# A change to a kernel

A Trainium2 kernel in raw Bass for eight cores. Each change is traced through the code before it is run; then its result is given, and at the end why.

## The inputs

From the reference program:

~~~python
D_MODEL = 1024
BATCH = 8
SEQ = 4096
DEPTH = 2
CHUNK = 64
EPS = 1e-6
SSD_HEADS = 16
SSD_HEAD_DIM = 64
SSD_INNER = SSD_HEADS * SSD_HEAD_DIM
SSD_GROUPS = 2
HEADS_PER_GROUP = SSD_HEADS // SSD_GROUPS
SSD_STATE = 128
SSD_CONV = 4
SSD_CONV_DIM = SSD_INNER + 2 * SSD_GROUPS * SSD_STATE
ATT_HEADS = 8
ATT_QK_DIM = 64
ATT_V_DIM = 2 * ATT_QK_DIM
ATT_QK_WIDTH = ATT_HEADS * 2 * ATT_QK_DIM
ATT_V_WIDTH = ATT_HEADS * ATT_V_DIM
ROPE_THETA = 500000.0
ROPE_DIM = ATT_QK_DIM // 4
Q_BLOCK = 128
N_BRANCHES = 2
IN_COLS = SSD_INNER + SSD_CONV_DIM + SSD_HEADS + 2 * ATT_QK_WIDTH + ATT_V_WIDTH + N_BRANCHES * D_MODEL
D_FF = ((8 * D_MODEL // 3 + 127) // 128) * 128
N_EXPERTS = 8
TOP_K = 2
D_FF_EXPERT = D_FF
N_DENSE = (DEPTH + 1) // 2
N_MOE = DEPTH // 2
kernel_name = "hybrid_ssd_diffattn_moe_trunk"
def setup_inputs(seed: int = 0) -> dict:
    key = jax.random.key(seed)
    ks = jax.random.split(key, 32)
    f32 = jnp.float32
    nrm = lambda k, shape, scale: jax.random.normal(k, shape, f32) * scale
    gain = lambda k, shape: 1.0 + 0.01 * jax.random.normal(k, shape, f32)
    dt0 = jnp.exp(jax.random.uniform(ks[5], (DEPTH, SSD_HEADS), f32, math.log(1e-3), math.log(1e-1)))
    return {
        "x": nrm(ks[0], (BATCH, SEQ, D_MODEL), 1.0),
        "norm_mix_w": gain(ks[1], (DEPTH, D_MODEL)),
        "w_in": nrm(ks[2], (DEPTH, D_MODEL, IN_COLS), D_MODEL ** -0.5),
        "conv_w": nrm(ks[3], (DEPTH, SSD_CONV, SSD_CONV_DIM), SSD_CONV ** -0.5),
        "conv_b": nrm(ks[4], (DEPTH, SSD_CONV_DIM), 0.01),
        "dt_bias": dt0 + jnp.log(-jnp.expm1(-dt0)),
        "a_log": jnp.log(jax.random.uniform(ks[6], (DEPTH, SSD_HEADS), f32, 1.0, 16.0)),
        "d_skip": gain(ks[7], (DEPTH, SSD_HEADS)),
        "ssd_norm_w": gain(ks[8], (DEPTH, SSD_INNER)),
        "q_norm_w": gain(ks[9], (DEPTH, ATT_QK_DIM)),
        "k_norm_w": gain(ks[10], (DEPTH, ATT_QK_DIM)),
        "lambda_q1": nrm(ks[11], (DEPTH, ATT_QK_DIM), 0.1),
        "lambda_k1": nrm(ks[12], (DEPTH, ATT_QK_DIM), 0.1),
        "lambda_q2": nrm(ks[13], (DEPTH, ATT_QK_DIM), 0.1),
        "lambda_k2": nrm(ks[14], (DEPTH, ATT_QK_DIM), 0.1),
        "subln_w": gain(ks[15], (DEPTH, ATT_V_DIM)),
        "gate_b": nrm(ks[16], (DEPTH, N_BRANCHES, D_MODEL), 0.01),
        "w_br_ssd": nrm(ks[17], (DEPTH, SSD_INNER, D_MODEL), SSD_INNER ** -0.5),
        "w_br_att": nrm(ks[18], (DEPTH, ATT_V_WIDTH, D_MODEL), ATT_V_WIDTH ** -0.5),
        "w_out": nrm(ks[19], (DEPTH, D_MODEL, D_MODEL), D_MODEL ** -0.5),
        "norm_ffn_w": gain(ks[20], (DEPTH, D_MODEL)),
        "ffn_w_gate": nrm(ks[21], (N_DENSE, D_MODEL, D_FF), D_MODEL ** -0.5),
        "ffn_w_up": nrm(ks[22], (N_DENSE, D_MODEL, D_FF), D_MODEL ** -0.5),
        "ffn_w_down": nrm(ks[23], (N_DENSE, D_FF, D_MODEL), D_FF ** -0.5),
        "router_w": nrm(ks[24], (N_MOE, D_MODEL, N_EXPERTS), D_MODEL ** -0.5),
        "moe_w_gate": nrm(ks[25], (N_MOE, N_EXPERTS, D_MODEL, D_FF_EXPERT), D_MODEL ** -0.5),
        "moe_w_up": nrm(ks[26], (N_MOE, N_EXPERTS, D_MODEL, D_FF_EXPERT), D_MODEL ** -0.5),
        "moe_w_down": nrm(ks[27], (N_MOE, N_EXPERTS, D_FF_EXPERT, D_MODEL), D_FF_EXPERT ** -0.5),
    }
~~~

## The kernel

This version passes the check below. Parts that the changes do not touch are left out, as marked.

~~~python
import math
import numpy as np
import ml_dtypes
import concourse.bass as bass
import concourse.mybir as mybir
from concourse.bass_utils import run_bass_kernel_spmd
from contextlib import ExitStack
F32 = mybir.dt.float32
BF16 = mybir.dt.bfloat16
AF = mybir.ActivationFunctionType
ALU = mybir.AluOpType
AX = mybir.AxisListType
D = 1024
IN_COLS = 7696
DFF = 2816
NFF = DFF // 128
NEXP = 8
EPS = 1e-6
O_Z, O_XBC, O_DT, O_Q, O_K, O_V, O_GS, O_GA = 0, 1024, 2560, 2576, 3600, 4624, 5648, 6672
class Sem:
    def __init__(self, h, name, is_dma):
        self.h, self.name, self.is_dma, self.total = h, name, is_dma, 0
class Buf:
    def __init__(self, name):
        self.name = name
        self.w = {}
        self.r = {}
        self.dsem = None
        self.dram = False
class Eng:
    def __init__(self, fw, name, eng, sem, self_sync):
        self.fw, self.name, self.e, self.sem, self.self_sync = fw, name, eng, sem, self_sync
        self.waited = {}
    def _wait(self, deps):
        for s, v in deps.items():
            if s is self.sem and not self.self_sync:
                continue
            if s.is_dma:
                v = s.total
            if self.waited.get(s, 0) >= v:
                continue
            self.e.wait_ge(s.h, v)
            self.waited[s] = v
            self.fw.n_waits += 1
    @staticmethod
    def _deps(reads, writes):
        deps = {}
        for b in reads:
            for s, v in b.w.items():
                if deps.get(s, 0) < v:
                    deps[s] = v
        for b in writes:
            for d in (b.w, b.r):
                for s, v in d.items():
                    if deps.get(s, 0) < v:
                        deps[s] = v
        return deps
    def op(self, fn, reads=(), writes=()):
        self._wait(self._deps(reads, writes))
        ins = fn()
        self.sem.total += 1
        ins.then_inc(self.sem.h, 1)
        tok = self.sem.total
        for b in reads:
            b.r[self.sem] = tok
        for b in writes:
            b.w = {self.sem: tok}
            b.r = {}
        self.fw.n_ins += 1
        return ins
    def dma(self, out_ap, in_ap, reads=(), writes=(), own=None, **kw):
        (dst,) = writes
        self._wait(self._deps(reads, writes))
        if own.dsem is None:
            own.dsem = self.fw.take_dma_sem()
        s = own.dsem
        ins = self.e.dma_start(out=out_ap, in_=in_ap, **kw)
        s.total += 16
        ins.then_inc(s.h, 16)
        for b in reads:
            b.r[s] = s.total
        if dst.dram:
            dst.w[s] = s.total
        else:
            if list(dst.w.keys()) == [s]:
                dst.w[s] = s.total
            else:
                dst.w = {s: s.total}
            dst.r = {}
        self.fw.n_dma += 1
        return ins
class FW:
    def __init__(self, nc, n_dma_sems=64):
# ... lines 94 to 98 left out
        for i in range(n_dma_sems):
            s = Sem(self.stack.enter_context(nc.semaphore(f"dq{i}")), f"dq{i}", True)
            self._free_dma.append(s)
            self._sems.append(s)
        def mk(name, eng, self_sync):
            s = Sem(self.stack.enter_context(nc.semaphore(f"e_{name}")), name, False)
            self._sems.append(s)
            return Eng(self, name, eng, s, self_sync)
# ... lines 107 to 110 left out
        self.sp = mk("sp", nc.sync, False)
        self.engs = (self.pe, self.act, self.dve, self.pool, self.sp)
    def take_dma_sem(self):
        return self._free_dma.pop()
    def release(self, bufs):
        for b in bufs:
            if b.dsem is not None:
                self._free_dma.insert(0, b.dsem)
                b.dsem = None
    def barrier(self):
        allv = {s: s.total for s in self._sems if s.total}
        for e in self.engs:
            e._wait(allv)
def host_consts(S):
    j = np.arange(128)
    same = (j[:, None] // 64) == (j[None, :] // 64)
    V = (same & (j[:, None] <= j[None, :])).astype(np.float32)
    U = (same & (j[:, None] > j[None, :])).astype(np.float32)
    OA = np.repeat((j < 64).astype(np.float32)[:, None], 128, 1)
    OB = np.repeat((j >= 64).astype(np.float32)[:, None], 128, 1)
    AD = (~((j[:, None] >= 64) & (j[None, :] < 64))).astype(np.float32)
    ID = np.eye(128, dtype=np.float32)
    ON = np.ones((128, 128), np.float32)
# ... lines 134 to 138 left out
W_SHAPES = {
# ... lines 140 to 148 left out
def build(S=4096, NL=2, debug=False, stop=None):
    NT = S // 128
    NB = S // 512
    nc = bass.Bass("TRN2", target_bir_lowering=False)
    fw = FW(nc)
    pe, act, dve, pool, sp = fw.pe, fw.act, fw.dve, fw.pool, fw.sp
    V_ = nc.vector
    A_ = nc.scalar
    G_ = nc.gpsimd
    T_ = nc.tensor
    def din(name, shape):
        return nc.dram_tensor(name, list(shape), F32, kind="ExternalInput").ap()
    I = {"x": din("x", (S, D))}
    for k, shp in W_SHAPES.items():
        I[k] = din(k, shp)
    c_masks = din("c_masks", (128, 7, 128))
    c_rope = din("c_rope", (S, 16))
    out = nc.dram_tensor("out", [S, D], F32, kind="ExternalOutput").ap()
    Bout = [Buf(f"out{t}") for t in range(NT)]
    for b_ in Bout:
        b_.dram = True
    def bsel(B, t):
        return B[t] if isinstance(B, list) else B
    Bin = Buf("in"); Bin.dram = True
    skind = "ExternalOutput" if debug else "Internal"
    def dscr(name, shape, dt):
        b = Buf(name); b.dram = True
        return nc.dram_tensor(name, list(shape), dt, kind=skind).ap(), b
    s_z, Bs_z = dscr("s_z", (S, D), BF16)
    s_q, Bs_q = dscr("s_q", (S, D), BF16)
    s_k, Bs_k = dscr("s_k", (S, D), BF16)
    s_v, Bs_v = dscr("s_v", (S, D), BF16)
    s_dt, Bs_dt = dscr("s_dt", (S, 16), F32)
    s_xbcT, Bs_xbcT = dscr("s_xbcT", (1536, S + 4), BF16)
    s_gT, Bs_gT = dscr("s_gT", (2048, S), BF16)
    s_qT, Bs_qT = dscr("s_qT", (8, 2, 128, S), BF16)
    s_kT, Bs_kT = dscr("s_kT", (8, 128, S), BF16)
    s_ysT, Bs_ysT = dscr("s_ysT", (D, S), BF16)
    s_yaT, Bs_yaT = dscr("s_yaT", (D, S), BF16)
    s_hT, Bs_hT = dscr("s_hT", (D, S), BF16)
    top = ExitStack()
    uniq = [0]
    def sbuf(st, name, shape, dt):
        uniq[0] += 1
        return st.enter_context(nc.sbuf_tensor(f"{name}_{uniq[0]}", list(shape), dt)), Buf(name)
    P = top.enter_context(nc.psum_tensor("P", [128, 8, 512], F32))
    BP = [Buf(f"P{i}") for i in range(8)]
    cm, Bcm = sbuf(top, "cm", (128, 7, 128), F32)
    cmb, Bcmb = sbuf(top, "cmb", (128, 7, 128), BF16)
    sp.dma(cm[:], c_masks[:, :, :], reads=[Bin], writes=[Bcm], own=Bcm)
    dve.op(lambda: V_.tensor_copy(out=cmb[:], in_=cm[:]), [Bcm], [Bcmb])
    Vf, Uf, OAf, OBf = cm[:, 0, :], cm[:, 1, :], cm[:, 2, :], cm[:, 3, :]
    ADb, IDb, ONb = cmb[:, 4, :], cmb[:, 5, :], cmb[:, 6, :]
    IDf = cm[:, 5, :]
    ONf = cm[:, 6, :]
    def rstd_from_ss(ss_ap, Bss, n):
        act.op(lambda: A_.activation(out=ss_ap, in_=ss_ap, func=AF.Sqrt, scale=1.0 / n, bias=EPS), [Bss], [Bss])
        dve.op(lambda: V_.reciprocal(out=ss_ap, in_=ss_ap), [Bss], [Bss])
    def norm_T(st, src, Bsrc, xT, BxT, tag, hook=None):
        NSL = 4
# ... lines 209 to 212 left out
        def chain(t):
# ... lines 214 to 216 left out
            yield
            act.op(lambda: A_.activation(out=jk[:], in_=x_[:], func=AF.Square, accum_out=ss_[:]), [Bx], [Bjk, Bss])
            yield
            act.op(lambda: A_.activation(out=ss_[:], in_=ss_[:], func=AF.Sqrt, scale=1.0 / D, bias=EPS), [Bss], [Bss])
            yield
            dve.op(lambda: V_.reciprocal(out=ss_[:], in_=ss_[:]), [Bss], [Bss])
            yield
            dve.op(lambda: V_.tensor_scalar(out=xn_[:], in0=x_[:], scalar1=ss_[:, 0:1], scalar2=None, op0=ALU.mult),
# ... lines 225 to 241 left out
        for t0 in range(0, NT, NSL):
# ... lines 243 to 250 left out
    def load_w(st_bufs, slot, src_rows_ap, ncols, scale_ap, Bscale):
        (wf, Bwf), (wb, Bwb) = st_bufs[slot]
        sp.dma(wf[:, :, :ncols], src_rows_ap.rearrange("(kc p) c -> p kc c", p=128), reads=[Bin], writes=[Bwf], own=Bwf)
        if scale_ap is None:
            pool.op(lambda: G_.tensor_copy(out=wb[:, :, :ncols], in_=wf[:, :, :ncols]), [Bwf], [Bwb])
        else:
            pool.op(lambda: G_.tensor_tensor(out=wb[:, :, :ncols], in0=wf[:, :, :ncols],
                                             in1=scale_ap.unsqueeze(2).broadcast_to([128, 8, ncols]), op=ALU.mult),
                    [Bwf, Bscale], [Bwb])
        return wb, Bwb
    def col_load(st, name, src_1d, n):
        t, B = sbuf(st, name, (128, n), F32)
        sp.dma(t[:], src_1d.rearrange("(c p) -> p c", p=128), reads=[Bin], writes=[B], own=B, allow_slow_non_contiguous=True)
        return t, B
    def bc_load(st, name, src_1d, n):
        t, B = sbuf(st, name, (128, n), F32)
        sp.dma(t[:], src_1d.partition_broadcast(128), reads=[Bin], writes=[B], own=B)
        return t, B
    evac_rr = [0]
    def evac_copy(out_ap, in_ap, reads, writes):
        evac_rr[0] ^= 1
        if evac_rr[0]:
            act.op(lambda: A_.copy(out=out_ap, in_=in_ap), reads, writes)
        else:
            dve.op(lambda: V_.tensor_copy(out=out_ap, in_=in_ap), reads, writes)
    wrot = [0, 0]
    def cast_load(wfs, src3, nk, ncols, scale_ap, Bscale, dst_ap, Bdst):
        wf, Bwf = wfs[wrot[0] % len(wfs)]
        wrot[0] += 1
        sp.dma(wf[:, :nk, :ncols], src3, reads=[Bin], writes=[Bwf], own=Bwf)
        if scale_ap is None:
            pool.op(lambda: G_.tensor_copy(out=dst_ap, in_=wf[:, :nk, :ncols]), [Bwf], [Bdst])
        else:
            pool.op(lambda: G_.tensor_tensor(out=dst_ap, in0=wf[:, :nk, :ncols],
                                             in1=scale_ap.unsqueeze(2).broadcast_to([128, nk, ncols]), op=ALU.mult),
                    [Bwf, Bscale], [Bdst])
    for L in range(NL):
        lam_init = 0.8 - 0.6 * math.exp(-0.3 * L)
        src, Bsrc = (I["x"], Bin) if L == 0 else (out, Bout)
        with ExitStack() as st:
# ... lines 291 to 314 left out
            def phaseB_gen():
                pend = load_w(wbufs, 0, I["w_in"][L][:, blocks[0][0]:blocks[0][0] + blocks[0][1]], blocks[0][1], nw[:, :], Bnw)
                for bi, (c0, ncol, kind, dst, Bd, d0) in enumerate(blocks):
# ... lines 318 to 322 left out
                    if kind in ("tok", "dt"):
                        for t in range(NT):
# ... lines 325 to 329 left out
                            if kind == "tok":
                                s_, Bs_ = stg[g % 4]
                                act.op(lambda: A_.copy(out=s_[:], in_=P[:, bank, :]), [BP[bank]], [Bs_])
                                sp.dma(dst[t * 128:(t + 1) * 128, d0:d0 + 512], s_[:], reads=[Bs_], writes=[Bd], own=Bs_)
                            else:
                                s_, Bs_ = stgf[g % 2]
                                act.op(lambda: A_.copy(out=s_[:], in_=P[:, bank, :16]), [BP[bank]], [Bs_])
                                sp.dma(dst[t * 128:(t + 1) * 128, :], s_[:], reads=[Bs_], writes=[Bd], own=Bs_)
                            stateB["g"] += 1
                            yield
                    else:
                        for cc in range(4):
                            for tb in range(NB):
                                g = stateB["g"]
                                bank = g % 4
                                for kc in range(8):
                                    pe.op(lambda: T_.matmul(P[:, bank, :], lhsT=wb[:, kc, cc * 128:(cc + 1) * 128],
                                                            rhs=xT[:, kc, tb * 512:(tb + 1) * 512], start=(kc == 0), stop=(kc == 7)),
                                          BxT[tb * 4:tb * 4 + 4] + [Bwb], [BP[bank]])
                                s_, Bs_ = stg[g % 4]
                                r0 = d0 + cc * 128
                                if kind == "xbc":
                                    act.op(lambda: A_.copy(out=s_[:], in_=P[:, bank, :]), [BP[bank]], [Bs_])
                                    sp.dma(dst[r0:r0 + 128, 4 + tb * 512:4 + (tb + 1) * 512], s_[:], reads=[Bs_], writes=[Bd], own=Bs_)
                                else:
                                    gi = r0 // 128
                                    act.op(lambda: A_.activation(out=s_[:], in_=P[:, bank, :], func=AF.Sigmoid, bias=gb[:, gi:gi + 1]),
                                           [BP[bank], Bgb], [Bs_])
                                    sp.dma(dst[r0:r0 + 128, tb * 512:(tb + 1) * 512], s_[:], reads=[Bs_], writes=[Bd], own=Bs_)
                                stateB["g"] += 1
                                yield
            rope, Brope = sbuf(st, "rope", (128, NT, 16), F32)
            sp.dma(rope[:], c_rope.rearrange("(t p) c -> p t c", p=128), reads=[Bin], writes=[Brope], own=Brope)
            wq, Bwq = bc_load(st, "wq", I["q_norm_w"][L], 64)
            wk, Bwk = bc_load(st, "wk", I["k_norm_w"][L], 64)
            dve.op(lambda: V_.tensor_scalar(out=wq[:], in0=wq[:], scalar1=0.125, scalar2=None, op0=ALU.mult), [Bwq], [Bwq])
            d1b = []
            for qi in range(2):
                d = {}
                d["xr"] = [sbuf(st, f"xr{qi}_{i}", (128, 16, 64), BF16) for i in range(2)]
                d["sq"] = sbuf(st, f"sq{qi}", (128, 16, 64), F32)
                d["s16"] = sbuf(st, f"s16{qi}", (128, 16), F32)
                d["xnf"] = sbuf(st, f"xnf{qi}", (128, 16, 64), F32)
                d["xb"] = sbuf(st, f"xb{qi}", (128, 16, 64), BF16)
                d["tmp"] = [sbuf(st, f"rt{qi}_{i}", (128, 16, 8), F32) for i in range(4)]
                d1b.append(d)
            xTs = [sbuf(st, f"xTs{i}", (128, 8, 128), BF16) for i in range(2)]
            xTq = [[sbuf(st, f"xTq{i}_{j}", (128, 8, 128), BF16) for j in range(2)] for i in range(2)]
            for i in range(2):
                for j in range(2):
                    pool.op(lambda: G_.memset(xTq[i][j][0][:], 0.0), [], [xTq[i][j][1]])
            def d1_gen(qi):
                srcd, Bsrcd, wt, Bwt, dstT, BdstT = ((s_q, Bs_q, wq, Bwq, s_qT, Bs_qT), (s_k, Bs_k, wk, Bwk, s_kT, Bs_kT))[qi]
                d = d1b[qi]
                (sq, Bsq), (s16, Bs16), (xnf, Bxnf), (xb_, Bxb_), tmp = d["sq"], d["s16"], d["xnf"], d["xb"], d["tmp"]
                for t in range(NT):
                    x_, Bx_ = d["xr"][t % 2]
                    sp.dma(x_[:].rearrange("p a b -> p (a b)"), srcd[t * 128:(t + 1) * 128, :], reads=[Bsrcd], writes=[Bx_], own=Bx_)
                    yield
                    dve.op(lambda: V_.tensor_tensor(out=sq[:], in0=x_[:], in1=x_[:], op=ALU.mult), [Bx_], [Bsq])
                    yield
                    dve.op(lambda: V_.tensor_reduce(out=s16[:], in_=sq[:], axis=AX.X, op=ALU.add), [Bsq], [Bs16])
                    yield
                    act.op(lambda: A_.activation(out=s16[:], in_=s16[:], func=AF.Sqrt, scale=1.0 / 64, bias=EPS), [Bs16], [Bs16])
                    yield
                    dve.op(lambda: V_.reciprocal(out=s16[:], in_=s16[:]), [Bs16], [Bs16])
                    yield
                    dve.op(lambda: V_.tensor_tensor(out=xnf[:], in0=x_[:], in1=s16[:].unsqueeze(2).broadcast_to([128, 16, 64]),
                                                    op=ALU.mult), [Bx_, Bs16], [Bxnf])
                    yield
                    pool.op(lambda: G_.tensor_tensor(out=xnf[:], in0=xnf[:], in1=wt[:].unsqueeze(1).broadcast_to([128, 16, 64]),
                                                     op=ALU.mult), [Bxnf, Bwt], [Bxnf])
                    yield
                    dve.op(lambda: V_.tensor_copy(out=xb_[:], in_=xnf[:]), [Bxnf], [Bxb_])
                    yield
                    cs = rope[:, t, 0:8].unsqueeze(1).broadcast_to([128, 16, 8])
                    sn = rope[:, t, 8:16].unsqueeze(1).broadcast_to([128, 16, 8])
                    r1, r2 = xnf[:, :, 0:8], xnf[:, :, 8:16]
                    for i, (a_, b_) in enumerate(((r1, cs), (r2, sn), (r2, cs), (r1, sn))):
                        dve.op(lambda: V_.tensor_tensor(out=tmp[i][0][:], in0=a_, in1=b_, op=ALU.mult), [Bxnf, Brope], [tmp[i][1]])
                        yield
                    dve.op(lambda: V_.tensor_tensor(out=xb_[:, :, 0:8], in0=tmp[0][0][:], in1=tmp[1][0][:], op=ALU.subtract),
                           [tmp[0][1], tmp[1][1]], [Bxb_])
                    yield
                    dve.op(lambda: V_.tensor_tensor(out=xb_[:, :, 8:16], in0=tmp[2][0][:], in1=tmp[3][0][:], op=ALU.add),
                           [tmp[2][1], tmp[3][1]], [Bxb_])
                    for _ in range(8):
                        yield
                    bank = 4 + 2 * qi + t % 2
                    pv = P[:, bank, :].bitcast(BF16)
                    for h in range(8):
                        pe.op(lambda: T_.transpose(out=pv[:, h * 128:(h + 1) * 128],
                                                   in_=xb_[:, 2 * h:2 * h + 2, :].rearrange("p a b -> p (a b)"), identity=IDb),
                              [Bxb_, Bcmb], [BP[bank]])
                    yield
                    pv3 = pv.rearrange("p (k t) -> p k t", k=8)
                    if qi == 0:
                        for j in range(2):
                            xq_, Bxq_ = xTq[t % 2][j]
                            evac_copy(xq_[j * 64:(j + 1) * 64], pv3[j * 64:(j + 1) * 64], [BP[bank]], [Bxq_])
                            sp.dma(s_qT[:, j].rearrange("h p s -> p h s")[:, :, t * 128:(t + 1) * 128], xq_[:], reads=[Bxq_],
                                   writes=[BdstT], own=Bxq_)
                    else:
                        xT_, BxT_ = xTs[t % 2]
                        evac_copy(xT_[:], pv3, [BP[bank]], [BxT_])
                        sp.dma(dstT.rearrange("h p s -> p h s")[:, :, t * 128:(t + 1) * 128], xT_[:], reads=[BxT_], writes=[BdstT], own=BxT_)
                    yield
            def zipper_w(pairs):
                live = [[g_, w_] for g_, w_ in pairs]
                while live:
                    for it in list(live):
                        for _ in range(it[1]):
                            try:
                                next(it[0])
                            except StopIteration:
                                live.remove(it)
                                break
            gB = phaseB_gen()
            while stateB["bi"] < 4:
                next(gB)
            zipper_w([(gB, 1), (d1_gen(0), 2), (d1_gen(1), 2)])
            fw.barrier()
            fw.release([Brope, Bwq, Bwk] + [b for _, b in d1b[0]["xr"] + d1b[1]["xr"] + xTs + xTq[0] + xTq[1]])
            fw.release(rel + [Bnw, Bgb, Bzt] + [b for (_, b) in stg] + [b for (_, b) in stgf] + [w[0][1] for w in wbufs])
        if stop == "B":
            break
        with ExitStack() as st:
            cw, Bcw = sbuf(st, "cw", (128, 4, 12), F32)
            for k in range(4):
                sp.dma(cw[:, k, :], I["conv_w"][L][k].rearrange("(c p) -> p c", p=128), reads=[Bin], writes=[Bcw], own=Bcw,
                       allow_slow_non_contiguous=True)
            cbc, Bcbc = col_load(st, "cbc", I["conv_b"][L], 12)
            cbrf, Bcbrf = sbuf(st, "cbrf", (1, 1280), F32)
            sp.dma(cbrf[:], I["conv_b"][L][0:1280].unsqueeze(0), reads=[Bin], writes=[Bcbrf], own=Bcbrf)
            cbr, Bcbr = sbuf(st, "cbr", (1, 1280), BF16)
            dve.op(lambda: V_.tensor_copy(out=cbr[:], in_=cbrf[:]), [Bcbrf], [Bcbr])
            diag, Bdiag = sbuf(st, "diag", (128, 12, 4, 128), BF16)
            for c in range(12):
                pool.op(lambda: G_.tensor_tensor(out=diag[:, c, :, :], in0=IDf.unsqueeze(1).broadcast_to([128, 4, 128]),
                                                 in1=cw[:, :, c].unsqueeze(2).broadcast_to([128, 4, 128]), op=ALU.mult),
                        [Bcm, Bcw], [Bdiag])
            dtb, Bdtb = bc_load(st, "dtb", I["dt_bias"][L], 16)
            aneg, Baneg = bc_load(st, "aneg", I["a_log"][L], 16)
            dsk, Bdsk = bc_load(st, "dsk", I["d_skip"][L], 16)
            act.op(lambda: A_.activation(out=aneg[:], in_=aneg[:], func=AF.Exp), [Baneg], [Baneg])
            dve.op(lambda: V_.tensor_scalar(out=aneg[:], in0=aneg[:], scalar1=-1.0, scalar2=None, op0=ALU.mult), [Baneg], [Baneg])
            hst, Bhst = sbuf(st, "hst", (128, 16, 64), F32)
# ... lines 477 to 491 left out
            R_, BR_ = sbuf(st, "R_", (128, 16, 128), F32)
            Es, BEs = sbuf(st, "Es", (128, 16, 128), F32)
            cbm, Bcbm = sbuf(st, "cbm", (128, 2, 128), F32)
            MT, BMT = sbuf(st, "MT", (128, 16, 128), BF16)
# ... lines 496 to 506 left out
            NS = NT * 16
# ... lines 508 to 652 left out
            def ssd_stage4(t):
                bank = 4 * ((t + 1) % 2) + 2
                pv = P[:, bank, :].bitcast(BF16)
                for kc in range(8):
                    pe.op(lambda: T_.transpose(out=pv[:, kc * 128:(kc + 1) * 128], in_=yn[:, kc * 128:(kc + 1) * 128],
                                               identity=IDb), [Byn, Bcmb], [BP[bank]])
                yT_, ByT_ = yTs[t % 2]
                evac_copy(yT_[:], pv.rearrange("p (k t) -> p k t", k=8), [BP[bank]], [ByT_])
                sp.dma(ysT_v[:, :, t * 128:(t + 1) * 128], yT_[:], reads=[ByT_], writes=[Bs_ysT], own=ByT_)
            def zipper(*gens):
                live = [g_ for g_ in gens if g_ is not None]
                while live:
                    for g_ in list(live):
                        try:
                            next(g_)
                        except StopIteration:
                            live.remove(g_)
            zipper(ssd_stage1(0))
            for t in range(NT + 1):
                zipper(ssd_stage1(t + 1) if t + 1 < NT else None,
                       ssd_stage2(t) if t < NT else None,
                       ssd_stage3(t - 1) if t >= 1 else None)
                if t >= 1:
                    ssd_stage4(t - 1)
            fw.barrier()
            fw.release([Bcw, Bcbc, Bcbrf, Bdtb, Baneg, Bdsk, BdtA] + [b for _, b in Uw + dtr + ztl + yTs])
        if stop == "C":
            break
# ... lines 681 to 684 left out
        sw8, Bsw8 = sbuf(stE, "sw8", (128, 8), F32)
        dve.op(lambda: V_.tensor_scalar(out=sw8[:], in0=sw1[:, 0:1].broadcast_to([128, 8]), scalar1=1.0 - lam_init, scalar2=None,
                                        op0=ALU.mult), [Bsw1], [Bsw8])
        Wr = [sbuf(stE, f"Wr{i}", (128, 8, 1024), BF16) for i in range(3)]
        def prefetch_E():
            for wi, (nm, sc, Bsc) in enumerate((("w_br_ssd", snw, Bsnw), ("w_br_att", sw8, Bsw8), ("w_out", None, None))):
                for hf in range(2):
                    cast_load(wfsE, I[nm][L][:, hf * 512:(hf + 1) * 512].rearrange("(k p) c -> p k c", p=128), 8, 512,
                              None if sc is None else sc[:, :], Bsc, Wr[wi][0][:, :, hf * 512:(hf + 1) * 512], Wr[wi][1])
        with ExitStack() as st:
            lv = [bc_load(st, f"lv{i}", I[n][L], 64) for i, n in enumerate(("lambda_q1", "lambda_k1", "lambda_q2", "lambda_k2"))]
            lp, Blp = sbuf(st, "lp", (128, 64), F32)
            le, Ble = sbuf(st, "le", (128, 2), F32)
            nlam, Bnlam = sbuf(st, "nlam", (128, 1), F32)
            for i in range(2):
                dve.op(lambda: V_.tensor_tensor(out=lp[:], in0=lv[2 * i][0][:], in1=lv[2 * i + 1][0][:], op=ALU.mult),
                       [lv[2 * i][1], lv[2 * i + 1][1]], [Blp])
                dve.op(lambda: V_.tensor_reduce(out=le[:, i:i + 1], in_=lp[:], axis=AX.X, op=ALU.add), [Blp], [Ble])
            act.op(lambda: A_.activation(out=le[:], in_=le[:], func=AF.Exp), [Ble], [Ble])
            dve.op(lambda: V_.tensor_tensor(out=nlam[:], in0=le[:, 1:2], in1=le[:, 0:1], op=ALU.subtract), [Ble], [Bnlam])
            dve.op(lambda: V_.tensor_scalar(out=nlam[:], in0=nlam[:], scalar1=-lam_init, scalar2=None, op0=ALU.add), [Bnlam], [Bnlam])
            QT = [sbuf(st, f"QT{i}", (128, 2, S), BF16) for i in range(2)]
            KT = [sbuf(st, f"KT{i}", (128, S), BF16) for i in range(2)]
            Vh = [sbuf(st, f"Vh{i}", (128, NT, 130), BF16) for i in range(2)]
            PT = [sbuf(st, f"PT{i}", (128, 512), BF16) for i in range(4)]
            accs = [sbuf(st, f"accs{i}", (128, 4, 386), F32) for i in range(2)]
            rs, Brs = sbuf(st, "rs", (128, 4, 2), F32)
            c1, Bc1 = sbuf(st, "c1", (128, 4), F32)
            t0, Bt0 = sbuf(st, "t0", (128, 4, 128), F32)
            t1, Bt1 = sbuf(st, "t1D", (128, 4, 128), F32)
            ssd_, Bssd = sbuf(st, "ssd", (128, 4), F32)
            yb, Byb = sbuf(st, "yb", (128, 4, 128), BF16)
            yaTs = [sbuf(st, f"yaTs{i}", (128, 512), BF16) for i in range(2)]
            for i in range(2):
                pool.op(lambda: G_.memset(Vh[i][0][:, :, 128:130], 1.0), [], [Vh[i][1]])
            LOOK = 3
            rot = {"gs": 0, "ge": 0, "pt": 0}
            def emit_scores(stp):
                h, qb, kt, j, QT_, BQT_, KT_, BKT_, Vh_, BVh_ = stp["a"]
                i = kt - 4 * qb
                qlo = 0 if i < 0 else i * 128
                sb = rot["gs"] % 4
                rot["gs"] += 1
                PT_, BPT_ = PT[rot["pt"] % 4]
                rot["pt"] += 1
                stp["pt"] = (PT_, BPT_)
                pe.op(lambda: T_.matmul(P[:, sb, qlo:512], lhsT=KT_[:, kt * 128:(kt + 1) * 128],
                                        rhs=QT_[:, j, qb * 512 + qlo:(qb + 1) * 512], start=True, stop=True),
                      [BKT_, BQT_], [BP[sb]])
                act.op(lambda: A_.activation(out=PT_[:, qlo:512], in_=P[:, sb, qlo:512], func=AF.Exp), [BP[sb]], [BPT_])
                if i >= 0:
                    pool.op(lambda: G_.tensor_tensor(out=PT_[:, qlo:qlo + 128], in0=PT_[:, qlo:qlo + 128], in1=ADb, op=ALU.mult),
                            [BPT_, Bcmb], [BPT_])
            def emit_av(stp):
                h, qb, kt, j, QT_, BQT_, KT_, BKT_, Vh_, BVh_ = stp["a"]
                i = kt - 4 * qb
                PT_, BPT_ = stp["pt"]
                for s_ in range(max(i, 0), 4):
                    first = (kt == 0 and j == 0)
                    last = (kt == 4 * qb + s_) and j == 1
                    pe.op(lambda: T_.matmul(P[:, 4 + s_, j * 256:j * 256 + 129], lhsT=PT_[:, s_ * 128:(s_ + 1) * 128],
                                            rhs=Vh_[:, kt, 0:129], start=first, stop=last, skip_group_check=True),
                          [BPT_, BVh_], [BP[4 + s_]])
                if kt == 4 * qb + 3 and j == 1:
                    emit_epi(h, qb)
            def emit_epi(h, qb):
                ac, Bac = accs[rot["ge"] % 2]
                ya_, Bya_ = yaTs[rot["ge"] % 2]
                rot["ge"] += 1
                dve.op(lambda: V_.tensor_copy(out=ac[:, :, 0:385], in_=P[:, 4:8, 0:385]), [BP[4], BP[5], BP[6], BP[7]], [Bac])
                dve.op(lambda: V_.reciprocal(out=rs[:], in_=ac[:, :, 128:385:256]), [Bac], [Brs])
                dve.op(lambda: V_.tensor_tensor(out=c1[:], in0=rs[:, :, 1], in1=nlam[:, 0:1].broadcast_to([128, 4]), op=ALU.mult),
                       [Brs, Bnlam], [Bc1])
                dve.op(lambda: V_.tensor_tensor(out=t0[:], in0=ac[:, :, 0:128], in1=rs[:, :, 0:1].broadcast_to([128, 4, 128]), op=ALU.mult),
                       [Bac, Brs], [Bt0])
                dve.op(lambda: V_.tensor_tensor(out=t1[:], in0=ac[:, :, 256:384], in1=c1[:].unsqueeze(2).broadcast_to([128, 4, 128]),
                                                op=ALU.mult), [Bac, Bc1], [Bt1])
                dve.op(lambda: V_.tensor_tensor(out=t0[:], in0=t0[:], in1=t1[:], op=ALU.add), [Bt0, Bt1], [Bt0])
                dve.op(lambda: V_.tensor_tensor(out=t1[:], in0=t0[:], in1=t0[:], op=ALU.mult), [Bt0], [Bt1])
                dve.op(lambda: V_.tensor_reduce(out=ssd_[:], in_=t1[:], axis=AX.X, op=ALU.add), [Bt1], [Bssd])
                act.op(lambda: A_.activation(out=ssd_[:], in_=ssd_[:], func=AF.Ln, scale=1.0 / 128, bias=EPS), [Bssd], [Bssd])
                act.op(lambda: A_.activation(out=ssd_[:], in_=ssd_[:], func=AF.Exp, scale=-0.5), [Bssd], [Bssd])
                dve.op(lambda: V_.tensor_tensor(out=yb[:], in0=t0[:], in1=ssd_[:].unsqueeze(2).broadcast_to([128, 4, 128]), op=ALU.mult),
                       [Bt0, Bssd], [Byb])
                eb = rot["gs"] % 4
                rot["gs"] += 1
                pv = P[:, eb, :].bitcast(BF16)
                for s_ in range(4):
                    pe.op(lambda: T_.transpose(out=pv[:, s_ * 128:(s_ + 1) * 128], in_=yb[:, s_, :], identity=IDb), [Byb, Bcmb], [BP[eb]])
                dve.op(lambda: V_.tensor_copy(out=ya_[:], in_=pv[:, 0:512]), [BP[eb]], [Bya_])
                sp.dma(s_yaT[h * 128:(h + 1) * 128, qb * 512:(qb + 1) * 512], ya_[:], reads=[Bya_], writes=[Bs_yaT], own=Bya_)
            def load_head(h):
                (QT_, BQT_), (KT_, BKT_), (Vh_, BVh_) = QT[h % 2], KT[h % 2], Vh[h % 2]
                sp.dma(QT_[:], s_qT[h].rearrange("j p s -> p j s"), reads=[Bs_qT], writes=[BQT_], own=BQT_)
                sp.dma(KT_[:], s_kT[h], reads=[Bs_kT], writes=[BKT_], own=BKT_)
                sp.dma(Vh_[:, :, 0:128], s_v.rearrange("(t p) c -> p t c", p=128)[:, :, h * 128:(h + 1) * 128],
                       reads=[Bs_v], writes=[BVh_], own=BVh_)
            steps = []
            for h in range(8):
                (QT_, BQT_), (KT_, BKT_), (Vh_, BVh_) = QT[h % 2], KT[h % 2], Vh[h % 2]
                for qb in range(NB):
                    for kt in range(4 * qb + 4):
                        for j in range(2):
                            steps.append({"a": (h, qb, kt, j, QT_, BQT_, KT_, BKT_, Vh_, BVh_), "load": (qb == 0 and kt == 0 and j == 0)})
            for n in range(len(steps) + LOOK):
                if n < len(steps):
                    stp = steps[n]
                    if stp["load"] and stp["a"][0] == 0:
                        for h in (0, 1):
                            load_head(h)
                        prefetch_E()
                    emit_scores(stp)
                if n - LOOK >= 0:
                    sm_ = steps[n - LOOK]
                    if sm_["load"] and 1 <= sm_["a"][0] <= 6:
                        load_head(sm_["a"][0] + 1)
                    emit_av(sm_)
            fw.barrier()
            fw.release([b for _, b in lv + QT + KT + Vh + yaTs])
        if stop == "D":
            stE.close()
            break
        with ExitStack() as st:
            (Wbs, BWbs), (Wba, BWba), (Wo, BWo) = Wr
            ysb = [sbuf(st, f"ysb{i}", (128, 8, 512), BF16) for i in range(2)]
            yab = [sbuf(st, f"yab{i}", (128, 8, 512), BF16) for i in range(2)]
# ... lines 811 to 817 left out
            for tb in range(NB):
                (ys_, Bys_), (ya_, Bya_), (gt_, Bgt_) = ysb[tb % 2], yab[tb % 2], gtb[tb % 2]
                tsl = slice(tb * 512, (tb + 1) * 512)
                sp.dma(ys_[:], s_ysT.rearrange("(k p) s -> p k s", p=128)[:, :, tsl], reads=[Bs_ysT], writes=[Bys_], own=Bys_)
                sp.dma(ya_[:], s_yaT.rearrange("(k p) s -> p k s", p=128)[:, :, tsl], reads=[Bs_yaT], writes=[Bya_], own=Bya_)
                sp.dma(gt_[:], s_gT.rearrange("(k p) s -> p k s", p=128)[:, :, tsl], reads=[Bs_gT], writes=[Bgt_], own=Bgt_)
                for cc in range(8):
                    ba, bb = (g % 2) * 2, (g % 2) * 2 + 1
                    g += 1
                    for kc in range(8):
                        pe.op(lambda: T_.matmul(P[:, ba, :], lhsT=Wbs[:, kc, cc * 128:(cc + 1) * 128], rhs=ys_[:, kc, :],
                                                start=(kc == 0), stop=(kc == 7)), [BWbs, Bys_], [BP[ba]])
                    for kc in range(8):
                        pe.op(lambda: T_.matmul(P[:, bb, :], lhsT=Wba[:, kc, cc * 128:(cc + 1) * 128], rhs=ya_[:, kc, :],
                                                start=(kc == 0), stop=(kc == 7)), [BWba, Bya_], [BP[bb]])
                    dve.op(lambda: V_.tensor_tensor(out=m1[:], in0=P[:, ba, :], in1=gt_[:, cc, :], op=ALU.mult), [BP[ba], Bgt_], [Bm1])
                    dve.op(lambda: V_.tensor_tensor(out=m2[:], in0=P[:, bb, :], in1=gt_[:, 8 + cc, :], op=ALU.mult), [BP[bb], Bgt_], [Bm2])
                    pool.op(lambda: G_.tensor_tensor(out=mT[:, cc, :], in0=m1[:], in1=m2[:], op=ALU.add), [Bm1, Bm2], [BmT])
                for tt in range(4):
                    t = tb * 4 + tt
# ... lines 838 to 909 left out
        FB = min(1024, S)
        NFB = S // FB
        with ExitStack() as st:
# ... lines 913 to 916 left out
            HT, BHT = sbuf(st, "HT", (128, NFF, FB), BF16)
# ... lines 918 to 924 left out
            def w_aps(e):
                if is_moe:
                    return I["moe_w_gate"][jx][e], I["moe_w_up"][jx][e], I["moe_w_down"][jx][e]
                return I["ffn_w_gate"][jx], I["ffn_w_up"][jx], I["ffn_w_down"][jx]
# ... lines 929 to 1003 left out
def kernel(**inputs):
    S = inputs["x"].shape[1]
# ... lines 1006 to 1017 left out
~~~

## The check

Each version is built for the chip and then run in the instruction-level simulator with its race detector on. The run must end, and the outputs must be finite and agree with the reference within bounds. A version can fail by a data race, a semaphore race, a deadlock, NaN or inf, wrong values, a read of memory that it has not written, or a refusal by the build. The simulator fills memory that was never written with NaN and refuses most reads of bytes that still belong to an earlier tile.

## Change 1, to the kernel above

~~~diff
--- before.py
+++ after.py
@@ -181,7 +181,7 @@
     s_dt, Bs_dt = dscr("s_dt", (S, 16), F32)
     s_xbcT, Bs_xbcT = dscr("s_xbcT", (1536, S + 4), BF16)
     s_gT, Bs_gT = dscr("s_gT", (2048, S), BF16)
-    s_qT, Bs_qT = dscr("s_qT", (8, 2, 128, S), BF16)
+    s_qT, Bs_qT = dscr("s_qT", (8, 128, S), BF16)
     s_kT, Bs_kT = dscr("s_kT", (8, 128, S), BF16)
     s_ysT, Bs_ysT = dscr("s_ysT", (D, S), BF16)
     s_yaT, Bs_yaT = dscr("s_yaT", (D, S), BF16)
@@ -373,11 +373,7 @@
                 d["xb"] = sbuf(st, f"xb{qi}", (128, 16, 64), BF16)
                 d["tmp"] = [sbuf(st, f"rt{qi}_{i}", (128, 16, 8), F32) for i in range(4)]
                 d1b.append(d)
-            xTs = [sbuf(st, f"xTs{i}", (128, 8, 128), BF16) for i in range(2)]
-            xTq = [[sbuf(st, f"xTq{i}_{j}", (128, 8, 128), BF16) for j in range(2)] for i in range(2)]
-            for i in range(2):
-                for j in range(2):
-                    pool.op(lambda: G_.memset(xTq[i][j][0][:], 0.0), [], [xTq[i][j][1]])
+            xTs = [[sbuf(st, f"xTs{i}_{j}", (128, 8, 128), BF16) for j in range(2)] for i in range(2)]
             def d1_gen(qi):
                 srcd, Bsrcd, wt, Bwt, dstT, BdstT = ((s_q, Bs_q, wq, Bwq, s_qT, Bs_qT), (s_k, Bs_k, wk, Bwk, s_kT, Bs_kT))[qi]
                 d = d1b[qi]
@@ -423,16 +419,9 @@
                               [Bxb_, Bcmb], [BP[bank]])
                     yield
                     pv3 = pv.rearrange("p (k t) -> p k t", k=8)
-                    if qi == 0:
-                        for j in range(2):
-                            xq_, Bxq_ = xTq[t % 2][j]
-                            evac_copy(xq_[j * 64:(j + 1) * 64], pv3[j * 64:(j + 1) * 64], [BP[bank]], [Bxq_])
-                            sp.dma(s_qT[:, j].rearrange("h p s -> p h s")[:, :, t * 128:(t + 1) * 128], xq_[:], reads=[Bxq_],
-                                   writes=[BdstT], own=Bxq_)
-                    else:
-                        xT_, BxT_ = xTs[t % 2]
-                        evac_copy(xT_[:], pv3, [BP[bank]], [BxT_])
-                        sp.dma(dstT.rearrange("h p s -> p h s")[:, :, t * 128:(t + 1) * 128], xT_[:], reads=[BxT_], writes=[BdstT], own=BxT_)
+                    xT_, BxT_ = xTs[qi][t % 2]
+                    evac_copy(xT_[:], pv3, [BP[bank]], [BxT_])
+                    sp.dma(dstT.rearrange("h p s -> p h s")[:, :, t * 128:(t + 1) * 128], xT_[:], reads=[BxT_], writes=[BdstT], own=BxT_)
                     yield
             def zipper_w(pairs):
                 live = [[g_, w_] for g_, w_ in pairs]
@@ -449,7 +438,7 @@
                 next(gB)
             zipper_w([(gB, 1), (d1_gen(0), 2), (d1_gen(1), 2)])
             fw.barrier()
-            fw.release([Brope, Bwq, Bwk] + [b for _, b in d1b[0]["xr"] + d1b[1]["xr"] + xTs + xTq[0] + xTq[1]])
+            fw.release([Brope, Bwq, Bwk] + [b for _, b in d1b[0]["xr"] + d1b[1]["xr"] + xTs[0] + xTs[1]])
             fw.release(rel + [Bnw, Bgb, Bzt] + [b for (_, b) in stg] + [b for (_, b) in stgf] + [w[0][1] for w in wbufs])
         if stop == "B":
             break
@@ -703,79 +692,90 @@
             act.op(lambda: A_.activation(out=le[:], in_=le[:], func=AF.Exp), [Ble], [Ble])
             dve.op(lambda: V_.tensor_tensor(out=nlam[:], in0=le[:, 1:2], in1=le[:, 0:1], op=ALU.subtract), [Ble], [Bnlam])
             dve.op(lambda: V_.tensor_scalar(out=nlam[:], in0=nlam[:], scalar1=-lam_init, scalar2=None, op0=ALU.add), [Bnlam], [Bnlam])
-            QT = [sbuf(st, f"QT{i}", (128, 2, S), BF16) for i in range(2)]
+            QT = [sbuf(st, f"QT{i}", (128, S), BF16) for i in range(2)]
             KT = [sbuf(st, f"KT{i}", (128, S), BF16) for i in range(2)]
             Vh = [sbuf(st, f"Vh{i}", (128, NT, 130), BF16) for i in range(2)]
-            PT = [sbuf(st, f"PT{i}", (128, 512), BF16) for i in range(4)]
-            accs = [sbuf(st, f"accs{i}", (128, 4, 386), F32) for i in range(2)]
+            NPT = 4
+            PT = [sbuf(st, f"PT{i}", (128, 2, 512), BF16) for i in range(NPT)]
+            accs = []
+            for i in range(2):
+                a_, _ = sbuf(st, f"accs{i}", (128, 4, 386), F32)
+                accs.append((a_, [Buf(f"accs{i}_{s_}") for s_ in range(4)]))
             rs, Brs = sbuf(st, "rs", (128, 4, 2), F32)
             c1, Bc1 = sbuf(st, "c1", (128, 4), F32)
             t0, Bt0 = sbuf(st, "t0", (128, 4, 128), F32)
             t1, Bt1 = sbuf(st, "t1D", (128, 4, 128), F32)
             ssd_, Bssd = sbuf(st, "ssd", (128, 4), F32)
-            yb, Byb = sbuf(st, "yb", (128, 4, 128), BF16)
+            ybs = [sbuf(st, f"yb{i}", (128, 4, 128), BF16) for i in range(2)]
             yaTs = [sbuf(st, f"yaTs{i}", (128, 512), BF16) for i in range(2)]
             for i in range(2):
                 pool.op(lambda: G_.memset(Vh[i][0][:, :, 128:130], 1.0), [], [Vh[i][1]])
-            LOOK = 3
-            rot = {"gs": 0, "ge": 0, "pt": 0}
+            LOOK = 2
+            EPI_DELAY = 8
+            rot = {"gs": 0, "ge": 0}
             def emit_scores(stp):
-                h, qb, kt, j, QT_, BQT_, KT_, BKT_, Vh_, BVh_ = stp["a"]
+                h, qb, kt, QT_, BQT_, KT_, BKT_, Vh_, BVh_ = stp["a"]
                 i = kt - 4 * qb
                 qlo = 0 if i < 0 else i * 128
-                sb = rot["gs"] % 4
+                sb = 2 * (rot["gs"] % 2)
+                PT_, BPT_ = PT[rot["gs"] % NPT]
                 rot["gs"] += 1
-                PT_, BPT_ = PT[rot["pt"] % 4]
-                rot["pt"] += 1
                 stp["pt"] = (PT_, BPT_)
-                pe.op(lambda: T_.matmul(P[:, sb, qlo:512], lhsT=KT_[:, kt * 128:(kt + 1) * 128],
-                                        rhs=QT_[:, j, qb * 512 + qlo:(qb + 1) * 512], start=True, stop=True),
-                      [BKT_, BQT_], [BP[sb]])
-                act.op(lambda: A_.activation(out=PT_[:, qlo:512], in_=P[:, sb, qlo:512], func=AF.Exp), [BP[sb]], [BPT_])
+                for j in range(2):
+                    pe.op(lambda: T_.matmul(P[:, sb + j, qlo:512], lhsT=KT_[j * 64:(j + 1) * 64, kt * 128:(kt + 1) * 128],
+                                            rhs=QT_[j * 64:(j + 1) * 64, qb * 512 + qlo:(qb + 1) * 512], start=True, stop=True),
+                          [BKT_, BQT_], [BP[sb + j]])
+                act.op(lambda: A_.activation(out=PT_[:, :, qlo:512], in_=P[:, sb:sb + 2, qlo:512], func=AF.Exp), [BP[sb], BP[sb + 1]], [BPT_])
                 if i >= 0:
-                    pool.op(lambda: G_.tensor_tensor(out=PT_[:, qlo:qlo + 128], in0=PT_[:, qlo:qlo + 128], in1=ADb, op=ALU.mult),
-                            [BPT_, Bcmb], [BPT_])
+                    dve.op(lambda: V_.memset(PT_[64:128, :, qlo:qlo + 64], 0.0), [], [BPT_])
             def emit_av(stp):
-                h, qb, kt, j, QT_, BQT_, KT_, BKT_, Vh_, BVh_ = stp["a"]
+                h, qb, kt, QT_, BQT_, KT_, BKT_, Vh_, BVh_ = stp["a"]
                 i = kt - 4 * qb
                 PT_, BPT_ = stp["pt"]
+                ac, Bacs = accs[rot["ge"] % 2]
                 for s_ in range(max(i, 0), 4):
-                    first = (kt == 0 and j == 0)
-                    last = (kt == 4 * qb + s_) and j == 1
-                    pe.op(lambda: T_.matmul(P[:, 4 + s_, j * 256:j * 256 + 129], lhsT=PT_[:, s_ * 128:(s_ + 1) * 128],
-                                            rhs=Vh_[:, kt, 0:129], start=first, stop=last, skip_group_check=True),
-                          [BPT_, BVh_], [BP[4 + s_]])
-                if kt == 4 * qb + 3 and j == 1:
-                    emit_epi(h, qb)
+                    for j in range(2):
+                        first = (kt == 0 and j == 0)
+                        last = (kt == 4 * qb + s_) and j == 1
+                        pe.op(lambda: T_.matmul(P[:, 4 + s_, j * 256:j * 256 + 129], lhsT=PT_[:, j, s_ * 128:(s_ + 1) * 128],
+                                                rhs=Vh_[:, kt, 0:129], start=first, stop=last, skip_group_check=True),
+                              [BPT_, BVh_], [BP[4 + s_]])
+                if i >= 0:
+                    dve.op(lambda: V_.tensor_copy(out=ac[:, i, 0:385], in_=P[:, 4 + i, 0:385]), [BP[4 + i]], [Bacs[i]])
+                if i == 3:
+                    return emit_epi(h, qb)
             def emit_epi(h, qb):
-                ac, Bac = accs[rot["ge"] % 2]
+                ac, Bacs = accs[rot["ge"] % 2]
                 ya_, Bya_ = yaTs[rot["ge"] % 2]
+                yb, Byb = ybs[rot["ge"] % 2]
                 rot["ge"] += 1
-                dve.op(lambda: V_.tensor_copy(out=ac[:, :, 0:385], in_=P[:, 4:8, 0:385]), [BP[4], BP[5], BP[6], BP[7]], [Bac])
-                dve.op(lambda: V_.reciprocal(out=rs[:], in_=ac[:, :, 128:385:256]), [Bac], [Brs])
+                dve.op(lambda: V_.reciprocal(out=rs[:], in_=ac[:, :, 128:385:256]), Bacs, [Brs])
                 dve.op(lambda: V_.tensor_tensor(out=c1[:], in0=rs[:, :, 1], in1=nlam[:, 0:1].broadcast_to([128, 4]), op=ALU.mult),
                        [Brs, Bnlam], [Bc1])
                 dve.op(lambda: V_.tensor_tensor(out=t0[:], in0=ac[:, :, 0:128], in1=rs[:, :, 0:1].broadcast_to([128, 4, 128]), op=ALU.mult),
-                       [Bac, Brs], [Bt0])
+                       Bacs + [Brs], [Bt0])
                 dve.op(lambda: V_.tensor_tensor(out=t1[:], in0=ac[:, :, 256:384], in1=c1[:].unsqueeze(2).broadcast_to([128, 4, 128]),
-                                                op=ALU.mult), [Bac, Bc1], [Bt1])
+                                                op=ALU.mult), Bacs + [Bc1], [Bt1])
                 dve.op(lambda: V_.tensor_tensor(out=t0[:], in0=t0[:], in1=t1[:], op=ALU.add), [Bt0, Bt1], [Bt0])
                 dve.op(lambda: V_.tensor_tensor(out=t1[:], in0=t0[:], in1=t0[:], op=ALU.mult), [Bt0], [Bt1])
                 dve.op(lambda: V_.tensor_reduce(out=ssd_[:], in_=t1[:], axis=AX.X, op=ALU.add), [Bt1], [Bssd])
-                act.op(lambda: A_.activation(out=ssd_[:], in_=ssd_[:], func=AF.Ln, scale=1.0 / 128, bias=EPS), [Bssd], [Bssd])
-                act.op(lambda: A_.activation(out=ssd_[:], in_=ssd_[:], func=AF.Exp, scale=-0.5), [Bssd], [Bssd])
-                dve.op(lambda: V_.tensor_tensor(out=yb[:], in0=t0[:], in1=ssd_[:].unsqueeze(2).broadcast_to([128, 4, 128]), op=ALU.mult),
-                       [Bt0, Bssd], [Byb])
-                eb = rot["gs"] % 4
-                rot["gs"] += 1
-                pv = P[:, eb, :].bitcast(BF16)
-                for s_ in range(4):
-                    pe.op(lambda: T_.transpose(out=pv[:, s_ * 128:(s_ + 1) * 128], in_=yb[:, s_, :], identity=IDb), [Byb, Bcmb], [BP[eb]])
-                dve.op(lambda: V_.tensor_copy(out=ya_[:], in_=pv[:, 0:512]), [BP[eb]], [Bya_])
-                sp.dma(s_yaT[h * 128:(h + 1) * 128, qb * 512:(qb + 1) * 512], ya_[:], reads=[Bya_], writes=[Bs_yaT], own=Bya_)
+                def part2():
+                    act.op(lambda: A_.activation(out=ssd_[:], in_=ssd_[:], func=AF.Ln, scale=1.0 / 128, bias=EPS), [Bssd], [Bssd])
+                    act.op(lambda: A_.activation(out=ssd_[:], in_=ssd_[:], func=AF.Exp, scale=-0.5), [Bssd], [Bssd])
+                    dve.op(lambda: V_.tensor_tensor(out=yb[:], in0=t0[:], in1=ssd_[:].unsqueeze(2).broadcast_to([128, 4, 128]), op=ALU.mult),
+                           [Bt0, Bssd], [Byb])
+                def part3():
+                    eb = 2 * (rot["gs"] % 2)
+                    rot["gs"] += 1
+                    pv = P[:, eb, :].bitcast(BF16)
+                    for s_ in range(4):
+                        pe.op(lambda: T_.transpose(out=pv[:, s_ * 128:(s_ + 1) * 128], in_=yb[:, s_, :], identity=IDb), [Byb, Bcmb], [BP[eb]])
+                    dve.op(lambda: V_.tensor_copy(out=ya_[:], in_=pv[:, 0:512]), [BP[eb]], [Bya_])
+                    sp.dma(s_yaT[h * 128:(h + 1) * 128, qb * 512:(qb + 1) * 512], ya_[:], reads=[Bya_], writes=[Bs_yaT], own=Bya_)
+                return part2, part3
             def load_head(h):
                 (QT_, BQT_), (KT_, BKT_), (Vh_, BVh_) = QT[h % 2], KT[h % 2], Vh[h % 2]
-                sp.dma(QT_[:], s_qT[h].rearrange("j p s -> p j s"), reads=[Bs_qT], writes=[BQT_], own=BQT_)
+                sp.dma(QT_[:], s_qT[h], reads=[Bs_qT], writes=[BQT_], own=BQT_)
                 sp.dma(KT_[:], s_kT[h], reads=[Bs_kT], writes=[BKT_], own=BKT_)
                 sp.dma(Vh_[:, :, 0:128], s_v.rearrange("(t p) c -> p t c", p=128)[:, :, h * 128:(h + 1) * 128],
                        reads=[Bs_v], writes=[BVh_], own=BVh_)
@@ -784,9 +784,13 @@
                 (QT_, BQT_), (KT_, BKT_), (Vh_, BVh_) = QT[h % 2], KT[h % 2], Vh[h % 2]
                 for qb in range(NB):
                     for kt in range(4 * qb + 4):
-                        for j in range(2):
-                            steps.append({"a": (h, qb, kt, j, QT_, BQT_, KT_, BKT_, Vh_, BVh_), "load": (qb == 0 and kt == 0 and j == 0)})
+                        steps.append({"a": (h, qb, kt, QT_, BQT_, KT_, BKT_, Vh_, BVh_), "load": (qb == 0 and kt == 0)})
+            due = []
+            def run_due(n, force=False):
+                while due and (force or due[0][0] <= n):
+                    due.pop(0)[1]()
             for n in range(len(steps) + LOOK):
+                run_due(n)
                 if n < len(steps):
                     stp = steps[n]
                     if stp["load"] and stp["a"][0] == 0:
@@ -798,7 +802,12 @@
                     sm_ = steps[n - LOOK]
                     if sm_["load"] and 1 <= sm_["a"][0] <= 6:
                         load_head(sm_["a"][0] + 1)
-                    emit_av(sm_)
+                    eps = emit_av(sm_)
+                    if eps is not None:
+                        due.append((n + 3, eps[0]))
+                        due.append((n + EPI_DELAY, eps[1]))
+                        due.sort(key=lambda d_: d_[0])
+            run_due(0, True)
             fw.barrier()
             fw.release([b for _, b in lv + QT + KT + Vh + yaTs])
         if stop == "D":
~~~

### Trace

1. The hunks in order.
- `s_qT` shrinks from (8, 2, 128, S) to (8, 128, S).
- `xTq` and its Pool memsets go. `xTs` becomes a 2×2 list indexed `[qi][t % 2]`.
- In `d1_gen`, one evacuation and one store serve both q and k.
- The release list names `xTs[0] + xTs[1]`.
- `QT` becomes (128, S), `PT` becomes (128, 2, 512) with 4 slots, each `accs` tile gets four `Buf`s, and `ybs` has two slots.
- `emit_scores` does both j with 64-row operands into banks sb and sb+1, one Exp over both banks, and a DVE memset instead of a Pool mask multiply.
- `emit_av` loops over j and copies bank 4+i at each diagonal step.
- `emit_epi` is split into an immediate part, `part2` and `part3`.
- `load_head` uses `s_qT[h]`. Steps lose j. A `due` list runs the parts at n+3 and n+8, with a forced flush.

2. Q layout: do the halves hold the two maps? The transpose input is `xb_[:, 2 * h:2 * h + 2, :]` flattened, so output partition j*64+d is component d of map j in head h. The old store kept rows 64j to 64j+63 in plane j and zeros elsewhere, and the full 128-row product with K therefore summed only half j. The new product `KT_[j * 64:(j + 1) * 64, ...]` with `QT_[j * 64:(j + 1) * 64, ...]` sums the same 64 terms. The values agree.

3. Who writes the new bytes? `evac_copy(xT_[:], pv3, ...)` writes all 128×8×128 elements, and pv3 was filled by eight transposes. The store covers every h, every p and the columns of tile t. For t=0 the slots are xTs[0][0] and xTs[1][0]; for t=1 they are [0][1] and [1][1]; t=2 returns to [0][0]. The evacuation at t=2 lists `BxT_` as a write, and `b.r` holds the store's semaphore at its total, so it waits for the full 16. The four tiles have distinct `own` semaphores, and all four are released after `fw.barrier()`. `QT_` is filled with shape (128, S) from `s_qT[h]`, of the same shape, after waiting on every writer in `Bs_qT.w`. No zero plane is needed any more.

4. Operand legality of the scores. Both operands of j=1 start at partition 64 with 64 rows, a legal start for a row group (TensorE: Matmul & The Clock Gate lists 0/32/64/96). Two such matmuls can be in the array together. Do they share a bank? j=0 writes `P[:, sb]` and j=1 writes `P[:, sb + 1]`, with sb in {0, 2}. The PSUM page warns about different row tiles in one bank at once. Bank 1 or 3 only ever gets rows 64–127 in this phase, and bank 0 or 2 gets rows 0–63 or the 128-row transposes of `part3`. Between such uses stands an ACT or DVE read for which the next PE write waits, through `BP[...]`. That reader itself waited for the earlier PE write. No overlap.

5. Does the Exp wait for both matmuls? It reads `[BP[sb], BP[sb + 1]]`; `_deps` takes the larger PE token, that of j=1. The same Trainium skill page states that concurrent MATMULs complete in program order, so the larger count implies the smaller. The activation spans two PSUM banks, 2×(512−qlo) elements, within ScalarE's PSUM limit; the output is the bf16 SBUF tile. With i=3, qlo=384 and both views are [128, 2, 128].

6. Mask. AD is zero where the row is ≥64 and the column <64. The memset covers `PT_[64:128, :, qlo:qlo + 64]` for both j, starting at partition 64. It lists no read, but `writes=[BPT_]` makes DVE wait on ACT's token in `b.w`. Afterwards `b.w` is only the DVE token; PE waits on it, and DVE had waited on ACT, so PE is behind the Exp too. Earlier PE readers of the slot were awaited by that Exp. Ordered.

7. PT rotation: `part3` also bumps `rot["gs"]`, so can a slot be rewritten before its AV is emitted? Scores(n) takes g. AV(n) is emitted in iteration n+2, after scores(n+2). Without a `part3`, scores(n+1) and (n+2) take g+1 and g+2. Epilogues are at least four steps apart, so at most one `part3` falls in between, giving g+3 at most. Mod 4 that never equals g. After AV, the PE read is in `b.r` and the next Exp waits. Banks: if `part3` takes a pair, the next scores take the other, and any reuse waits on the reader through BP.

8. Accumulators. For qb=0, kt=0: the matmuls for s_=0 are j=0 with start, then j=1 without. The start clears the bank's bits, so j=1 overwrites columns 256–384. Then bank 4 is copied. At kt=1, s_ runs 1 to 3, so bank 4 is untouched, and bank 5 is finished and copied. At kt=3 bank 7 is copied and the epilogue starts. For qb=1, kt=0 to 3 have i<0, with no copy; kt=4 finishes bank 4. Bank 4's next start waits on the DVE read in `BP[4].r`. Does the copy hit a bank PE writes at the same time? It waits for PE's token, and later AVs of this block write only higher banks.

Which `accs` slot? `rot["ge"]` changes only in `emit_epi`, so all four copies and the epilogue use one slot. The epilogue reads `Bacs`, all four Bufs. Columns 129–255 are copied as before and never used in arithmetic; the bf16 transposes in `d1_gen` wrote all 512 words of banks 4 to 7 earlier.

9. Delayed parts and single buffers t0 and ssd_. Shortest spacing: the last block of a head at iteration n, then qb=0 of the next head at n+4. `part2` runs at the top of n+3, before the overwrite of t0 and ssd_ is emitted at n+4. `part3` runs at n+8. The second epilogue's `part2` at n+7 writes the other `ybs` slot. With NB=1 a third epilogue falls at n+8, but its `part2`, which writes the first slot, comes at n+11, after `part3` at n+8. Closures hold local `yb`, `ya_`, h and qb per call, so no late binding.

10. The flush. The final AV is at n=len+1. `run_due(0, True)` pops the sorted list: with NB=1 the final `part2` (n+3), the previous `part3` (n+4), then the final `part3` (n+8). Each `part2` precedes its own `part3`. The barrier follows, so `s_yaT` is complete.

11. Head loads. `load_head(h+1)` is emitted at the first AV of head h, iteration start+2. It overwrites the slot of head h−1, whose last score and AV are already emitted and recorded in `b.r`. Head h+1's first scores come at start+4 or later. Heads 0 and 1 load up front, and h=6 loads 7.

12. Deadlock and space. Every wait names a count already emitted, so no cycle can form. QT loses 2·S·2 bytes, PT gains 4 KiB and yb gains 1 KiB per partition; at S=4096 that is a net loss, and phase B shrinks too. The self-sync flags of DVE and ACT lie in lines left out; same-engine dependences here go through `_deps` in the same form.

13. Weighing: nothing found fails. The riskiest access is the pair of row-tiled score matmuls and the two-bank Exp, closed by separate banks sb and sb+1 and by `[BP[sb], BP[sb + 1]]`. Next is the PT rotation sharing `gs`, closed by LOOK = 2 with four slots. The forecast is a pass.

Verdict before the run: it passes the check (chance of passing: 90 in 100).

### Result

The version passed the check. It also gave the right result on a Trainium2 chip.

## Why change 1 passed

A near version failed with a data race:

~~~text
RaceCondition: Serialization hazard (Pool instruction with Q7 core 4 writing SBUF partitions 64-79 then Pool instruction with Q7 core 0 writing SBUF partitions 64-79): the earlier instruction is Pool instruction #233 and engine Pool is only synchronized with Pool instructions through #232 when the current instruction issues; two Q7 cores both reading, or both writing, the same 16 SBUF partitions at the same time can corrupt data and hang the Pool engine (seen on trn2 hardware). Make the Pool engine wait for the earlier instruction's completion before it issues the current one.
Earlier instruction:
[cut]
~~~

From that version to this one:

~~~diff
--- before.py
+++ after.py
@@ -728,5 +728,5 @@
                 act.op(lambda: A_.activation(out=PT_[:, :, qlo:512], in_=P[:, sb:sb + 2, qlo:512], func=AF.Exp), [BP[sb], BP[sb + 1]], [BPT_])
                 if i >= 0:
-                    pool.op(lambda: G_.memset(PT_[64:128, :, qlo:qlo + 64], 0.0), [], [BPT_])
+                    dve.op(lambda: V_.memset(PT_[64:128, :, qlo:qlo + 64], 0.0), [], [BPT_])
             def emit_av(stp):
                 h, qb, kt, QT_, BQT_, KT_, BKT_, Vh_, BVh_ = stp["a"]
@@ -805,5 +805,5 @@
                     eps = emit_av(sm_)
                     if eps is not None:
-                        due.append((n + EPI_DELAY - 3, eps[0]))
+                        due.append((n + 3, eps[0]))
                         due.append((n + EPI_DELAY, eps[1]))
                         due.sort(key=lambda d_: d_[0])
~~~

The easiest place to break is the mask of diagonal tiles. It now touches partitions 64–127 only, and the line that keeps it right is `dve.op(lambda: V_.memset(PT_[64:128, :, qlo:qlo + 64], 0.0), [], [BPT_])`.

The near version issued it with `pool.op`. There core 0 writes partitions 64–79, while in a Pool instruction that starts at partition 0 and covers 128 partitions core 4 writes them. The message names exactly this pair of cores. The memset waits only for the history of `BPT_`, which holds no earlier Pool instruction on another buffer, so Pool was synchronized only through #232 when #233 mattered. Instruction #233 is likely the last cast of `prefetch_E()`, which is emitted just before the first `emit_scores`; the message's text is cut before it names the buffer.

The old kernel's mask multiply started at partition 0, so its core map matched its neighbours'.

With the memset on DVE, the printed Pool work of this phase, the `Vh` memsets and the casts, all starts at partition 0. `BPT_` still orders Exp, memset and the AV matmuls across engines.

The trace in hindsight. The forecast was right. Steps 4 to 6 and 9 decided it: separate banks for the row tiles, the Exp behind both matmuls, the memset ordered by `BPT_`, and `part2` at n+3 ahead of the next write of `t0` at n+4.

The trace left out the risk that the near run exposes. Step 6 orders the memset with ACT and PE but never asks what a start at partition 64 would mean on Pool, or why the engine changed. Its reasons are therefore incomplete.

Step 12 rested on left-out self-sync flags for DVE and ACT; the simulator pass settles that doubt for the checker, and the right result on the chip agrees with it.

To carry over. When a full-partition Pool operation is narrowed to an operand starting at partition 64, check which Q7 core writes each 16 partitions against the preceding Pool instructions, and whether Pool waits for them even where no buffer is shared.
